# A change to a kernel

A Trainium2 kernel in Tile. Each change is traced through the code before it is run; then its result is given, and at the end why.

## The inputs

From the reference program:

~~~python
D_MODEL = 2048
BATCH = 1
SEQ = 256
DEPTH = 2
N_A = DEPTH // 2
N_B = DEPTH - N_A
EPS = 1e-6
D_FF = 4 * D_MODEL
GLA_HEADS = 4
GLA_DK = (D_MODEL // 2) // GLA_HEADS
GLA_DV = D_MODEL // GLA_HEADS
GLA_GATE_RANK = 16
GLA_GATE_TAU = 16.0
GLA_CHUNK = 64
GLA_QK = GLA_HEADS * GLA_DK
GLA_VV = GLA_HEADS * GLA_DV
GLA_IN = 2 * GLA_QK + 2 * GLA_VV + GLA_GATE_RANK
SWA_HEAD_DIM = 64
SWA_Q_HEADS = D_MODEL // SWA_HEAD_DIM
SWA_KV_HEADS = SWA_Q_HEADS // 8
SWA_GROUP = SWA_Q_HEADS // SWA_KV_HEADS
SWA_WINDOW = 128
SWA_BLOCK = 128
kernel_name = "yoco_gla_swa_sink_hybrid"
_drawn_inputs = setup_inputs
def setup_inputs(seed: int = 0) -> dict:
    key = jax.random.key(seed)
    ks = jax.random.split(key, 20)
    n = jax.random.normal
    f = jnp.float32
    D = D_MODEL
    kvw = SWA_KV_HEADS * SWA_HEAD_DIM
    return {
        "x": n(ks[0], (BATCH, SEQ, D), f),
        "norm_mix": 1.0 + 0.02 * n(ks[1], (DEPTH, D), f),
        "norm_mlp": 1.0 + 0.02 * n(ks[2], (DEPTH, D), f),
        "mlp_w1": n(ks[3], (DEPTH, D, D_FF), f) * D ** -0.5,
        "mlp_w2": n(ks[4], (DEPTH, D_FF, D), f) * D_FF ** -0.5,
        "a_w_in": n(ks[5], (N_A, D, GLA_IN), f) * D ** -0.5,
        "a_w_g2": n(ks[6], (N_A, GLA_GATE_RANK, GLA_QK), f) * GLA_GATE_RANK ** -0.5,
        "a_b_g": 0.1 * n(ks[7], (N_A, GLA_QK), f),
        "a_g_o": 1.0 + 0.02 * n(ks[8], (N_A, GLA_DV), f),
        "a_w_o": n(ks[9], (N_A, GLA_VV, D), f) * GLA_VV ** -0.5,
        "kv_norm": 1.0 + 0.02 * n(ks[10], (D,), f),
        "kv_w_k": n(ks[11], (D, kvw), f) * D ** -0.5,
        "kv_w_v": n(ks[12], (D, kvw), f) * D ** -0.5,
        "kv_g_k": 1.0 + 0.02 * n(ks[13], (SWA_HEAD_DIM,), f),
        "b_w_q": n(ks[14], (N_B, D, SWA_Q_HEADS * SWA_HEAD_DIM), f) * D ** -0.5,
        "b_g_q": 1.0 + 0.02 * n(ks[15], (N_B, SWA_HEAD_DIM), f),
        "b_sinks": 0.5 * n(ks[16], (N_B, SWA_Q_HEADS), f),
        "b_w_o": n(ks[17], (N_B, SWA_Q_HEADS * SWA_HEAD_DIM, D), f) * D ** -0.5,
    }
def setup_inputs(seed=0):
    import zlib
    import numpy as np
    out = dict(_drawn_inputs(seed))
    spreads = {}
    factors = {'a_g_o': 5.132, 'kv_norm': 8.0, 'kv_g_k': 8.0, 'b_g_q': 8.0, 'b_sinks': 34.54}
    for name, (base, spread) in spreads.items():
        noise = np.random.default_rng([zlib.crc32(name.encode()), seed]).standard_normal(out[name].shape)
        drawn = base * np.exp(spread * noise) if base else spread * noise
        out[name] = __import__('jax').numpy.asarray(drawn.astype(out[name].dtype))
    for name, factor in factors.items():
        out[name] = (out[name] * factor).astype(out[name].dtype)
    return out
~~~

## The kernel

This version passes the check below. Parts that the changes do not touch are left out, as marked.

~~~python
from contextlib import ExitStack
import concourse.bass as bass
import concourse.tile as tile
from concourse import mybir
from concourse.masks import make_identity
from concourse._compat import with_exitstack
F32 = mybir.dt.float32
F32R = mybir.dt.float32r
I32 = mybir.dt.int32
AF = mybir.ActivationFunctionType
ALU = mybir.AluOpType
AX = mybir.AxisListType
PSUM = bass.MemoryType.PSUM
P = 128
T = 256
NT = T // P
D = 2048
KT = D // P
C = 512
NC4 = D // C
EPS = 1e-6
H = 4
DK = 256
DV = 512
RANK = 16
TAU = 16.0
GLR0 = 6144
LEVELS = (64, 32, 16, 8, 4, 2, 1)
HD = 64
NEG = -1.0e30
WS = 3
WHL = 4
WPRI = 60
QPRI = 100
LV = 2
WARM = 11
# ... lines 37 to 42 stand in the diff
@with_exitstack
def yoco_kernel(ctx: ExitStack, tc: tile.TileContext, x, norms, mlp_w1, mlp_w2, a_w_in, w_glr, w_gate, a_g_o, a_w_o,
                kv_w_k, kv_w_v, kv_g_k, b_w_q, b_g_q, b_sinks, b_w_o, out):
    nc = tc.nc
    const = ctx.enter_context(tc.tile_pool(name="const", bufs=1))
    xp = ctx.enter_context(tc.tile_pool(name="xp", bufs=NC4))
    actp = ctx.enter_context(tc.tile_pool(name="actp", bufs=8))
    wp = ctx.enter_context(tc.tile_pool(name="wp", bufs=2))
    sm = ctx.enter_context(tc.tile_pool(name="sm", bufs=2))
    ps = {tag: ctx.enter_context(tc.tile_pool(name=f"ps_{tag}", bufs=n, space=PSUM))
          for tag, n in (("tp", 2), ("ms", 2), ("acc", 4))}
    def bank(shape, tag, dtype=F32):
        return ps[tag].tile(shape, dtype, name=tag, tag=tag)
    def small():
        return bank([P, C], "ms")
    due, now = {}, [0]
    def later(n, fn):
        due.setdefault(now[0] + n, []).append(fn)
    def tick():
        now[0] += 1
        for fn in due.pop(now[0], ()):
            fn()
    def mm(o, l, r, start=True, stop=True, **kw):
        nc.tensor.matmul(o, lhsT=l, rhs=r, start=start, stop=stop, **kw)
# ... lines 67 to 73 left out
    with tc.high_priority(offset=WPRI):
        nc.scalar.dma_start(out=gT, in_=norms)
    G_MIX0, G_MIX1, G_MLP0, G_MLP1, G_KV = (gT[:, KT * i:KT * (i + 1)] for i in range(5))
    idle = bank([P, P], "ms")
    for _ in range(WARM):
        mm(idle, ones, ones)
    warm = const.tile([P, 1], F32, name="warm")
    nc.scalar.copy(out=warm, in_=ones[:, 0:1])
    mhalf = const.tile([P, 8], F32, name="mhalf")
    nc.gpsimd.memset(mhalf, -0.5)
    def halve(ws, o=C, n=2, between=None):
        whs = [wp.tile([P, 2, C], F32R, name="wh", tag="wh", bufs=WHL) for _ in range(2)]
        wl = wp.tile([P, 4, C], F32R, name="wl", tag="wl", bufs=WS)
        with tc.high_priority(offset=WPRI):
            for k in range(0, 4, n):
                wh = whs[k // 2]
                js, ks = slice(k % 2, k % 2 + n), slice(k, k + n)
                with ExitStack() as order:
                    if between:
                        for ins in between(k):
                            order.enter_context(tc.issue_after(ins.ins))
                    w = ws[k // 2] if isinstance(ws, list) else ws[:, ks, :o]
                    h = nc.scalar.copy(out=wh[:, js, :o], in_=w)
                    l = nc.vector.tensor_sub(out=wl[:, ks, :o], in0=w, in1=wh.bitcast(F32)[:, js, :o])
                if between:
                    last[:] = h, l
        return [(whs[k // 2][:, k % 2], wl[:, k]) for k in range(4)]
    def split_w(parts, step=4, queue=nc.sync, between=None):
        ws = wp.tile([P, 4, C], F32, name="ws", tag="ws", bufs=WS)
        with tc.high_priority(offset=WPRI):
# ... lines 104 to 112 left out
    def piece(w, col, n=C):
        return lambda kq: [w[kq * C:(kq + 1) * C, col:col + n]]
    def gemm_mov(src, act, evac, step=4):
        accs = []
        def run(kq):
            if kq == 0:
                accs.extend(bank([P, C], "acc") for _ in range(NT))
            halves = split_w(src(kq), step)
            ah, al, _ = act[kq]
            for k in range(4):
                wh, wl = halves[k]
                for t in reversed(range(NT)):
                    tt = slice(t * P, (t + 1) * P)
                    st, sp = kq == 0 and k == 0, kq == 3 and k == 3
                    mm(accs[t], ah[:, k, tt], wh, st, False, skip_group_check=True)
                    mm(accs[t], ah[:, k, tt], wl, False, False, skip_group_check=True)
                    mm(accs[t], al[:, k, tt], wh, False, sp, skip_group_check=True)
                if k == 1:
                    tick()
            tick()
            if kq == 3:
                for t in reversed(range(NT)):
                    evac(t, accs[t])
        return run
    def gemm_sta(src, act, evac, widths=(P, P, P, P), step=4, first=(nc.sync,)):
        nf = len(widths)
        accs = []
        def run(kq):
            if kq == 0:
                accs.extend(bank([P, 2, T], "acc") for _ in range((nf + 1) // 2))
            halves = split_w(src(kq), step, *(() if kq else first))
            ah, al, _ = act[kq]
            for k in range(4):
                wh, wl = halves[k]
                for f in range(nf):
                    st, sp = kq == 0 and k == 0 and f % 2 == 0, kq == 3 and k == 3
                    o = accs[f // 2][:widths[f], f % 2, :]
                    fs = slice(f * P, f * P + widths[f])
                    mm(o, wh[:, fs], ah[:, k], st, False, skip_group_check=True)
                    mm(o, wl[:, fs], ah[:, k], False, False, skip_group_check=True)
                    mm(o, wh[:, fs], al[:, k], False, sp, skip_group_check=True)
                if k == 1:
                    tick()
            tick()
            if kq == 3:
                for b, acc in enumerate(accs):
                    evac(b, acc)
        return run
    wide_tags = [("acc",) * 4, ("tp", "ms", "tp", "ms")]
    def gemm_wide(src, act, evac, last=False):
# ... lines 163 to 165 left out
        def run(kq):
            if kq == 0:
                accs.extend(bank([P, 2, T], tag) for tag in tags)
            halves = split_w(src(kq))
            ah, _, a = act[kq]
            order = [(k, f) for k in range(4) for f in range(4)]
            if kq == 0:
                order = [(k, 2 * h + f) for h in range(2) for k in range(4) for f in range(2)]
            if last and kq == 3:
                order = [(k, f) for f in range(4) for k in range(4)]
            for i, (k, f) in enumerate(order):
                wh, wl = (w[:, f * P:(f + 1) * P] for w in halves[k])
                mm(accs[f].rearrange("p u t -> p (u t)"), wh, a[:, k].rearrange("p u t -> p (u t)"),
                   kq == 0 and k == 0, False, skip_group_check=True)
                mm(accs[f][:, 1], wl, ah[:, k], False, kq == 3 and k == 3, skip_group_check=True)
                if i == 7:
                    tick()
                if last and kq == 3 and k == 3:
                    evac(f, accs[f])
            tick()
            if kq == 3 and not last:
# ... lines 187 to 192 stand in the diff
    def new_act():
        a = actp.tile([P, 4, 2, T], F32R, name="act", tag="act")
        return a[:, :, 0], a[:, :, 1], a
    def scaled(act, kt, src, gcol):
        ah, al, _ = act
        h = nc.scalar.activation(out=ah[:, kt], in_=src, func=AF.Copy, scale=gcol)
        l = nc.vector.scalar_tensor_tensor(out=al[:, kt], in0=src, scalar=gcol, in1=ah.bitcast(F32)[:, kt],
                                           op0=ALU.mult, op1=ALU.subtract)
        return h, l
    def rsqrt(o, v, src, mul, n):
        nc.vector.tensor_scalar(out=v, in0=src, scalar1=mul, scalar2=EPS, op0=ALU.mult, op1=ALU.add)
        nc.gpsimd.tensor_tensor(out=o, in0=v, in1=mhalf[:, :n], op=ALU.pow)
    def along(rb, r):
        pt = small()
        for t in range(NT):
            rw = sm.tile([P, P], F32, name="rw", tag="rw")
            nc.vector.tensor_scalar(out=rw, in0=ones, scalar1=r[:, t:t + 1], scalar2=None, op0=ALU.mult)
            mm(pt[:, t * P:(t + 1) * P], rw, ident)
        nc.scalar.copy(out=rb, in_=pt[:, :T])
    def twice(rb):
        return rb.rearrange("p (o n) -> p o n", o=1).broadcast_to([P, 2, T])
    xt = [xp.tile([P, 4, T], F32, name="xt", tag="xt") for c in range(NC4)]
    act0 = []
    def load_x(c):
        for k in range(0, 4, 2):
            r = c * C + k * P
            with tc.high_priority(offset=WPRI):
                nc.sync.dma_start(out=xt[c][:, k:k + 2], in_=x[r:r + 2 * P].rearrange("(k p) t -> p k t", p=P))
        act0.append(new_act())
        if c:
            for kt in range(4):
                scaled_x(c, kt)
    def scaled_x(c, kt):
        return scaled(act0[c], kt, xt[c][:, kt], G_MIX0[:, c * 4 + kt:c * 4 + kt + 1])
    def scaled_x0(k):
        if k % 2 == 0:
            with ExitStack() as order:
                for ins in last:
                    order.enter_context(tc.issue_after(ins.ins))
                scaled_x(0, k)
                last[:] = scaled_x(0, k + 1)
        return last
    last = []
    rstd = sm.tile([P, NT], F32, name="rstd", tag="rstd")
    rb = sm.tile([P, T], F32, name="rb", tag="rb")
    ga = ExitStack()
    gp = ga.enter_context(tc.tile_pool(name="gp", bufs=1))
    wx0 = gp.tile([P, 2, C], F32, name="wx0")
    ss, rbq = wx0[:, 0].rearrange("p (a t) -> p a t", a=2), wx0[:, 1, :T]
    rb4, rbq4 = (a.rearrange("p (o t n) -> p o t n", o=1, t=NT).broadcast_to([P, 2, NT, P]) for a in (rb, rbq))
    sqx = []
    def square_x(c):
        if c % 2 == 0:
            sqx.append(actp.tile([P, 2, 4, T], F32, name="sqx", tag="act"))
# ... lines 247 to 266 left out
    g2 = ga.enter_context(tc.tile_pool(name="g2", bufs=2))
# ... lines 268 to 285 left out
    wgh = gp.tile([P, 1024], F32R, name="wgh")
# ... lines 287 to 291 left out
        nc.scalar.copy(out=wgh, in_=wg)
        nc.vector.tensor_sub(out=wgl, in0=wg, in1=wgh.bitcast(F32))
    def glr(acc, n):
        ws = wp.tile([P, KT, P], F32, name="ws", tag="ws", bufs=WS)
        nc.sync.dma_start(out=ws, in_=w_glr.rearrange("(k p) n -> p k n", p=P))
        for j in range(2):
            js = slice(8 * j, 8 * j + 8)
            wh = wp.tile([P, 8, P], F32R, name="wh", tag="wh", bufs=WHL)
# ... lines 300 to 338 left out
        nc.scalar.copy(out=two(bT[c2 // 2], c2 % 2), in_=bp)
    def half(a, s, first, width):
        if width:
            o, ot, last = (0, s, [1, s]) if first else (s, -s, [1, s])
        else:
            o, ot, last = s - 1, 1, [0, s]
# ... lines 345 to 347 left out
        m = g2.tile([P, 2, 4 * P], F32, name="mlev", tag="mlev")
# ... lines 349 to 384 left out
        m = g2.tile([P, NT, 4, P], F32, name="mlev", tag="mlev")
# ... lines 386 to 398 left out
    w_in = a_w_in[0]
    def gemm_k(c, step=4, first=(nc.sync,)):
        def evac_k(b, acc):
            def scale():
                nc.vector.tensor_mul(out=two(kTt[c], b), in0=acc.rearrange("p c (t n) -> p c t n", t=NT), in1=rb4)
            later(7 if c == 0 else 1, scale)
        return gemm_sta(piece(w_in, 1024 + c * C), act0, evac_k, step=step, first=first)
    def gemm_q(c):
        def evac_q(b, acc):
            nc.vector.tensor_mul(out=two(qT[c], b), in0=acc.rearrange("p c (t n) -> p c t n", t=NT), in1=rbq4)
        return gemm_sta(piece(w_in, c * C), act0, evac_q)
    def levels(hp, n):
        later(4, lambda: diag(hp))
        for i, s in enumerate(LEVELS):
            later(n + 2 * i, lambda s=s: level(s, hp))
        later(n + 2 * len(LEVELS), lambda: cross(hp))
    run = gemm_k(0, step=1, first=(nc.scalar, scaled_x0))
    for c in range(NC4):
        load_x(c)
        if c == NC4 - 1:
            rstd_x()
        run(c)
    later(3, load_gate)
    glr(bank([P, 2, T], "tp"), 3)
    for hh in range(2):
        for t in range(NT):
            later(6 + 2 * hh + t, lambda t=t, hh=hh: gate(t, hh))
    for c2 in range(4):
        later(CS + c2, lambda c2=c2: cumsum(c2))
    go_all(gemm_q(0))
    levels(0, CS - 6)
    go_all(gemm_k(1))
    go_all(gemm_q(1))
    levels(1, 1)
    vs, gs = {}, {}
    def mix(h, t, act):
        op = bank([P, DV], "ms")
        if t == 0:
            mm(op, AT[:, 0, h], vs[h, 0])
        else:
            mm(op, AT[:, 2, h], vs[h, 0], True, False)
            mm(op, AT[:, 1, h], vs[h, 1], False, True)
        junk = sm.tile([P, C], F32, name="junk", tag="junk", bufs=1)
        ov = sm.tile([P, 2], F32, name="ov", tag="ov")
        nc.scalar.activation(out=junk, in_=op, func=AF.Square, accum_out=ov[:, 0:1])
        rsqrt(ov[:, 1:2], ov[:, 0:1], ov[:, 0:1], 1.0 / DV, 1)
        og = g2.tile([P, DV], F32, name="og", tag="og")
        nc.vector.scalar_tensor_tensor(out=og, in0=op, scalar=ov[:, 1:2], in1=gs[h, t], op0=ALU.mult, op1=ALU.mult)
        oh = g2.tile([P, DV], F32R, name="oh", tag="oh")
        ol = g2.tile([P, DV], F32R, name="ol", tag="ol")
        nc.scalar.copy(out=oh, in_=og)
        nc.gpsimd.tensor_sub(out=ol, in0=og, in1=oh.bitcast(F32))
        def flip():
            tt = slice(0, P) if t == 0 else slice(T - 1, P - 1, -1)
            for src, dst in ((oh, act[0]), (ol, act[1])):
                tp = bank([P, 4, P], "tp", F32R)
                for k in range(4):
# ... lines 456 to 461 stand in the diff
        us = []
        for c in cs:
            if b == 0:
                xh[c] = new_act()
            u = g2.tile([P, 2, T], F32, name="xu", tag="oh")
            for j in range(2):
                kt = 2 * b + j
                nc.vector.scalar_tensor_tensor(out=u[:, j], in0=xt[c][:, kt], scalar=G_MIX0[:, c * 4 + kt:c * 4 + kt + 1],
                                               in1=rb, op0=ALU.mult, op1=ALU.mult)
            ah, al, _ = xh[c]
            nc.scalar.copy(out=ah[:, bs], in_=u)
            nc.vector.tensor_sub(out=al[:, bs], in0=u, in1=ah.bitcast(F32)[:, bs])
            us.append(u)
        if cs[0]:
            return
        if b == 0:
            pair = actp.tile([P, 2, 2, 4, P], F32R, name="cmb", tag="act")
# ... lines 479 to 539 stand in the diff
        for t in range(NT):
            vs[h, t] = g2.tile([P, DV], F32, name="v", tag="v", bufs=4)
            gs[h, t] = g2.tile([P, DV], F32, name="g", tag="g", bufs=4)
        x11, x21, x12, x22 = vs[h, 0], vs[h, 1], gs[h, 0], gs[h, 1]
# ... lines 544 to 582 stand in the diff
            acto[h] = new_act()
        mix(h, t, acto[h])
    for h in range(H):
        def evac_v(t, acc, h=h):
            v = g2.tile([P, DV], F32, name="v", tag="v", bufs=4)
            nc.scalar.activation(out=v, in_=acc, func=AF.Copy, scale=rstd[:, t:t + 1])
            vs[h, t] = v
        def evac_r(t, acc, h=h):
            g = g2.tile([P, DV], F32, name="g", tag="g", bufs=4)
            nc.scalar.activation(out=g, in_=acc, func=AF.Silu, scale=rstd[:, t:t + 1])
            nc.gpsimd.tensor_mul(out=g, in0=g, in1=go)
            gs[h, t] = g
        if h < 2:
            if h == 2 - 1:
                for n, fn in ((6, (0, 0, 1)), (8, (1, 0, 1)), (11, (0, 2)), (12, (1, 2)), (13, (0, 3)), (14, (1, 3))):
                    later(n, lambda fn=fn: normed(*fn))
            go_all(gemm_mov(piece(w_in, 2048 + h * C), act0, evac_v))
            go_all(gemm_mov(piece(w_in, 4096 + h * C), act0, evac_r))
        else:
            seven_vr(h)
        for t in range(NT):
            later(2 + t, lambda h=h, t=t: mix_head(h, t))
    xs = [None] * NC4
    def turn_x(c):
        tps = [bank([P, 4, P], "tp") for _ in range(NT)]
        for t in range(NT):
            src = xt[c][:, :, :P]
            if t:
                src = g2.tile([P, 4, P], F32, name="xr", tag="og")
                nc.scalar.copy(out=src, in_=xt[c][:, :, T - 1:P - 1:-1])
            for k in range(4):
                nc.tensor.transpose(out=tps[t][:, k, :], in_=src[:, k], identity=ident)
        xs[c] = xp.tile([P, NT, C], F32, name="xs", tag="xt")
        for t in range(NT):
            nc.scalar.copy(out=xs[c][:, t], in_=tps[t].rearrange("p k n -> p (k n)"))
    def back(c, b):
        tp = bank([P, 2, NT, P], "tp")
        for j in range(2):
            for t in range(NT):
                nc.tensor.transpose(out=tp[:, j, t], in_=xs[c][:, t, (2 * b + j) * P:(2 * b + j + 1) * P],
                                    identity=ident)
        return tp.rearrange("p j t n -> p j (t n)")
    def operands(acts, gains, c, b):
        tp = back(c, b)
        for a, g in zip(acts, gains):
            if b == 0:
                a[c] = new_act()
# ... lines 630 to 636 stand in the diff
                return
            junk = sm.tile([P, C], F32, name="junk", tag="junk", bufs=1)
            nc.scalar.activation(out=junk, in_=xs[c][:, t], func=AF.Square, accum_out=sq[:, t, c:c + 1])
# ... lines 640 to 646 stand in the diff
        return (sm.tile([P, NT, NC4], F32, name="sq", tag="sq"), sm.tile([P, NT], F32, name="rstd", tag="rstd"))
    def rstd_of(r, sq):
# ... lines 649 to 658 stand in the diff
        for c, kq in ((0, 0), (0, 1), (1, 0), (1, 1), (0, 2), (1, 2)):
            runs[c](kq)
        assert not due
# ... lines 662 to 673 stand in the diff
        mp = mx.enter_context(tc.tile_pool(name="mp", bufs=2))
        rb = sm.tile([P, T], F32, name="rb", tag="rb")
        later(RS + 2, lambda: along(rb, r))
        rb2 = twice(rb)
        sq, nr = new_norm() if gains else (None, None)
        acts = [{} for _ in gains]
        wide_tags.sort()
        vs = [mp.tile([P, C], F32, name=f"v{n}", bufs=1) for n in range(2)]
        def pause():
            pt = small()
            for i in range(2):
                mm(pt[:, i:i + 1], ident, ones[:, 0:1])
        def new_ops():
            pairs = [actp.tile([P, 2, 2, 4, P], F32R, name="ops", tag="act") for _ in range(2)]
            return [t[:, i] for t in pairs for i in range(2)] + \
                [mp.tile([P, 2, 4, P], F32R, name=f"op{i}", bufs=1) for i in range(3)]
        def combine(op, odd, uf):
            ua, ub = (uf[c] for c in sorted(uf)[-2:]) if odd else (uf[max(uf)], None)
            def half(i, a):
                nc.scalar.copy(out=op[i][:, 0], in_=a)
# ... lines 694 to 698 left out
            if not odd:
                half(0, ua[:, :, :P])
                half(6, less(ua[:, :, :P], ua[:, :, P:]))
                return
            e = less(ua[:, :, P:], ub[:, :, P:])
            s = less(ua[:, :, :P], e)
            half(4, e)
            half(2, less(ub[:, :, :P], s))
            half(5, s)
            half(1, ub[:, :, :P])
            half(3, ub[:, :, P:])
        def seven(w, n, op, us, g, final, acts, gains, sq, nr):
            c0, c1 = 2 * n, 2 * n + 1
            x11, x21, x12, x22 = (xs[c][:, t] for c in (c0, c1) for t in range(NT))
            v = vs[n]
            def block(i, j):
                return w[i * C:(i + 1) * C, (c0 + j) * C:(c0 + j + 1) * C]
            def load(pool, tag, bufs, i, j):
                ws = pool.tile([P, 4, C], F32, name=tag, tag=tag, bufs=bufs)
                with tc.high_priority(offset=WPRI):
                    nc.sync.dma_start(out=ws, in_=block(i, j).rearrange("(k p) n -> p k n", p=P))
                return ws
            def more(ws, i, j):
                with tc.high_priority(offset=WPRI):
                    nc.gpsimd.dma_start(out=ws, in_=block(i, j).rearrange("(k p) n -> p k n", p=P), accum_op=ALU.add)
            banks = {}
            def use(b):
                if b in banks:
                    return banks[b], False
                banks[b] = bank([P, C], {"D": "tp", "E": "ms", "F": "ms"}.get(b, "acc"))
                return banks[b], True
            def product(b, o, ws):
                p, st = use(b)
                halves = halve(ws)
                for k in range(4):
                    wh, wl = halves[k]
                    mm(p, op[o][:, 0, k], wh, st and k == 0, False, skip_group_check=True)
                    mm(p, op[o][:, 0, k], wl, False, False, skip_group_check=True)
                    mm(p, op[o][:, 1, k], wh, False, k == 3, skip_group_check=True)
                tick()
                return p
            def plain(i, j, b0, b1, apart=False):
                halves = split_w([block(i, j)])
                ah, al, _ = us[i]
                ps_ = [use(b) for b in (b0, b1)]
                order = [(k, t) for k in range(4) for t in range(NT)]
                for n, (k, t) in enumerate(sorted(order, key=lambda kt: kt[1]) if apart else order):
                    wh, wl = halves[k]
                    p, st = ps_[t]
                    tt = slice(t * P, (t + 1) * P)
                    mm(p, ah[:, k, tt], wh, st and k == 0, False, skip_group_check=True)
                    mm(p, ah[:, k, tt], wl, False, False, skip_group_check=True)
                    mm(p, al[:, k, tt], wh, False, k == 3, skip_group_check=True)
                    if n % 4 == 3:
                        tick()
            add = lambda o, p: nc.vector.tensor_add(out=o, in0=p, in1=o)
            sub = lambda o, p: nc.vector.tensor_sub(out=o, in0=o, in1=p)
# ... lines 756 to 782 left out
            b12 = load(wp, "ws", WS, 0, 1)
# ... lines 784 to 794 left out
            b21 = load(wp, "ws", WS, 1, 0)
# ... lines 796 to 803 left out
        for g in range(4):
            w = w2[g * D:(g + 1) * D]
            seven_of = 0 if g == 3 and not gains else 2
            us, op, uf = {}, None, {}
            later(1 if g else RS + 5, pause)
            for c in range(NC4):
# ... lines 810 to 814 left out
                def evac_u(f, acc, c=c, ms=ms):
# ... lines 816 to 824 left out
                    bs = slice(f - 1, f + 1)
                    nc.vector.scalar_tensor_tensor(out=m, in0=m, scalar=0.0, in1=rb2, op0=ALU.max, op1=ALU.mult)
                    nc.scalar.activation(out=uf[c][:, bs], in_=m, func=AF.Square)
                    if c >= seven_of:
                        ah, al, _ = us[c]
# ... lines 830 to 855 left out
        nc.scalar.copy(out=xt[c][:, 2 * b:2 * b + 2], in_=back(c, b))
    (actk, actq), rstd = mlp(mlp_w1[0], mlp_w2[0], actm, rm, (G_KV, G_MIX1))
    sa = ExitStack()
    sp = sa.enter_context(tc.tile_pool(name="sp", bufs=1))
    s2 = sa.enter_context(tc.tile_pool(name="s2", bufs=2))
# ... lines 861 to 888 left out
    def head_norm(acc, n, t):
        sq = s2.tile([P, n, HD], F32, name="hsq", tag="hsq")
# ... lines 891 to 895 left out
    def flip(src, n, dst):
        for i in range(0, n, 4):
            tp = bank([P, 4, P], "tp", F32R)
# ... lines 899 to 912 left out
        nc.scalar.copy(out=khl[:, 0], in_=kn2)
# ... lines 914 to 917 left out
    acta = [None] * 4
# ... lines 919 to 928 left out
            q = s2.tile([P, 8, P], F32R, name="qTt", tag="qTt")
# ... lines 930 to 947 left out
    def softmax(g, t, sc):
        f = qTs[g, t][1]
        st = s2.tile([P, 4, 8], F32, name="st", tag="st")
        nmx, es, su, rd = (st[:, i] for i in range(4))
        nc.vector.tensor_reduce(out=nmx, in_=sc, axis=AX.X, op=ALU.max)
# ... lines 953 to 955 left out
        nc.gpsimd.tensor_sub(out=es, in0=nmx, in1=nsink[:, 8 * g:8 * g + 8])
        for h in range(8):
            nc.scalar.activation(out=sc[:, h], in_=sc[:, h], func=AF.Exp, bias=nmx[:, h:h + 1], scale=f[:, h:h + 1],
                                 accum_out=su[:, h:h + 1])
        nc.scalar.activation(out=es, in_=es, func=AF.Exp)
        nc.vector.tensor_add(out=rd, in0=su, in1=es)
        nc.vector.reciprocal(out=rd, in_=rd)
        nc.vector.tensor_mul(out=sc, in0=sc, in1=st[:, 3].rearrange("p (b o) -> p b o", o=1).broadcast_to([P, 8, P]))
    def masked(t, sc):
        scp = sc.rearrange("p (a f) n -> p f a n", f=2)
        pos = []
        for f in range(2):
            tp = bank([P, 4, P], "tp")
            for p in range(4):
                nc.tensor.transpose(out=tp[:, p, :], in_=scp[:, f, p], identity=ident)
            po = s2.tile([P, 4, P], F32, name="po", tag="po")
            if t == 0:
                nc.scalar.copy(out=po, in_=tp)
                pos.append(((po, 0),))
            else:
                pv = s2.tile([P, 4, P], F32, name="pv", tag="pv")
                for o, m in ((po, ownT), (pv, prevT)):
                    nc.vector.tensor_mul(out=o, in0=tp, in1=rows(m, 4))
                pos.append(((po, 1), (pv, 0)))
        return pos
    def weighted(g, t, pos):
        if acta[g] is None:
            acta[g] = new_act()
        ah, al, _ = acta[g]
        ops = bank([P, 4, P], "ms")
        for f in range(2):
            for i, (p, w) in enumerate(pos[f]):
                mm(ops[f * HD:(f + 1) * HD], vv[:, w, g], p, i == 0, i == t)
        tt = slice(t * P, (t + 1) * P)
        nc.scalar.copy(out=ah[:, :, tt], in_=ops)
        nc.vector.tensor_sub(out=al[:, :, tt], in0=ops, in1=ah.bitcast(F32)[:, :, tt])
    def attend(g):
        sc, pos = {}, {}
        def a(t):
            sc[t] = s2.tile([P, 8, P], F32, name="sc", tag="sc")
            scores(g, t, sc[t])
            softmax(g, t, sc[t])
        def b(t):
            pos[t] = masked(t, sc[t])
        for t in range(NT):
            sa_, sb_, sc_ = (x[t] for x in (ATT if g < 3 else ATT_LAST))
            later(sa_, lambda t=t: a(t))
            later(sb_, lambda t=t: b(t))
            later(sc_, lambda t=t: weighted(g, t, pos[t]))
# ... lines 1005 to 1011 stand in the diff
        "b_w_q", "b_g_q", "b_sinks", "b_w_o"]
_OUTS = [((D, T), "float32")]
def _layout(inputs):
    import numpy as _np
    r = {k: _np.asarray(v) for k, v in inputs.items()}
    x = r["x"][0]
    r["x"] = _np.concatenate([x[:P], x[:P - 1:-1]]).T
    norms = _np.concatenate([r["norm_mix"], r["norm_mlp"], r["kv_norm"][None]])
    r["norms"] = norms.reshape(5 * KT, P).T
    r["w_glr"], r["w_gate"] = _np.zeros((D, P), x.dtype), _np.zeros((P, H * DK), x.dtype)
    for i in range(3):
        r["w_glr"][:, 32 * i:32 * i + RANK] = r["a_w_in"][0][:, GLR0:]
        r["w_gate"][32 * i:32 * i + RANK] = r["a_w_g2"][0]
    r["w_gate"][96] = r["a_b_g"][0]
    return {n: _np.ascontiguousarray(r[n]) for n in _INS}
def kernel(**inputs):
# ... lines 1028 to 1034 left out
    for name, a in _layout(inputs).items():
        arrays[f"in_{name}_dram"] = a
        args.append(nc.dram_tensor(f"in_{name}_dram", a.shape, _mybir.dt.from_np(a.dtype), kind="ExternalInput").ap())
    for i, (shape, dtype) in enumerate(_OUTS):
        dt = _mybir.dt.from_np(_np.dtype(dtype))
        args.append(nc.dram_tensor(f"out_{i}_dram", shape, dt, kind="ExternalOutput").ap())
# ... lines 1041 to 1043 left out
    return _np.ascontiguousarray(r.results[0]["out_0_dram"].T)[None]
~~~

## The check

Each version is built for the chip and then run in the instruction-level simulator with its race detector on. The run must end, and the outputs must be finite and agree with the reference within bounds. A version can fail by a data race, a semaphore race, a deadlock, NaN or inf, wrong values, a read of memory that it has not written, or a refusal by the build. The simulator fills memory that was never written with NaN and refuses most reads of bytes that still belong to an earlier tile. Tile gives a tile its slot at its first write; tiles of one tag take their slots in the order in which the code first writes them, while other ready work may be reordered; a deadlock over slots is found when the kernel is built. The race detector takes semaphore waits and drains, with what follows from them, as order. Queue order serves between TensorE's matmuls and transposes, except in the row-tile case below; on another engine it does not order a compute instruction's write after an earlier compute instruction's read, whatever the distance. It also counts as data races, when nothing orders them, two engines on one PSUM bank and 32-partition quadrant, reads included; two matmuls from different row tiles of one tiling mode into one bank and quadrant; and two Pool instructions in which different Q7 cores both read or both write the same 16 partitions, the cores being counted from each operand's start partition. A wait on an engine's compute instruction covers its earlier compute instructions. Most reads of SBUF or PSUM bytes last written under another tensor's name are refused, padding included.

## Change 1, to the kernel above

~~~diff
--- before.py
+++ after.py
@@ -37,6 +37,7 @@
 CS = 13
 RS = 4
 MX = 2
+COMB = (1, 3)
 SQ = (3, 2)
 ATT = (5, 3), (10, 8), (11, 10)
 ATT_LAST = (5, 3), (10, 8), (11, 10)
@@ -187,6 +188,82 @@
                 for f in range(4):
                     evac(f, accs[f])
         return run
+    class Seven:
+        def __init__(self, block, act, es, wx):
+            self.at, self.act, self.wx, self.banks = block, act, wx, {}
+            self.e5, self.s2, self.s4, self.e7 = ([o[:, 0], o[:, 1]] for o in es)
+        def block(self, i, j):
+            return self.at(i, j).rearrange("(k p) n -> p k n", p=P)
+        def use(self, b):
+            if b in self.banks:
+                return self.banks[b], False
+            self.banks[b] = bank([P, C], "tp" if b == "D" else "acc")
+            return self.banks[b], True
+        def load(self, i, j):
+            ws = wp.tile([P, 4, C], F32, name="ws", tag="ws", bufs=WS)
+            with tc.high_priority(offset=WPRI):
+                nc.sync.dma_start(out=ws, in_=self.block(i, j))
+            return ws
+        def load_x(self, i, j, more=True):
+            with tc.high_priority(offset=WPRI):
+                for n in range(2):
+                    o, a = self.wx[n], self.block(i, j)[:, 2 * n:2 * n + 2]
+                    if more:
+                        nc.gpsimd.dma_start(out=o, in_=a, accum_op=ALU.add)
+                    else:
+                        nc.sync.dma_start(out=o, in_=a)
+        def token(self, c, t):
+            return [a[:, :, t * P:(t + 1) * P] for a in self.act[c][:2]]
+        def product(self, b, o, ws):
+            p, st = self.use(b)
+            halves = halve(ws)
+            for k in range(4):
+                wh, wl = halves[k]
+                mm(p, o[0][:, k], wh, st and k == 0, False, skip_group_check=True)
+                mm(p, o[0][:, k], wl, False, False, skip_group_check=True)
+                mm(p, o[1][:, k], wh, False, k == 3, skip_group_check=True)
+            tick()
+            return p
+        def plain(self, i, j, b0, b1):
+            halves = halve(self.load(i, j))
+            ps_ = [self.use(b) for b in (b0, b1)]
+            for k in range(4):
+                wh, wl = halves[k]
+                for t in range(NT):
+                    p, st = ps_[t]
+                    a, l = self.token(i, t)
+                    mm(p, a[:, k], wh, st and k == 0, False, skip_group_check=True)
+                    mm(p, a[:, k], wl, False, False, skip_group_check=True)
+                    mm(p, l[:, k], wh, False, k == 3, skip_group_check=True)
+                if k % 2:
+                    tick()
+        def run(self, after):
+            self.load_x(0, 0, False)
+            p = self.product("A", self.token(0, 0), self.wx)
+            self.load_x(0, 1)
+            after["p1"](p)
+            self.plain(2, 1, "E", "F")
+            y = self.load(1, 1)
+            self.product("E", self.s4, y)
+            b12 = self.load(0, 1)
+            with tc.high_priority(offset=WPRI):
+                nc.vector.tensor_add(out=b12, in0=b12, in1=y)
+            after["p7"](self.product("C", self.e7, b12))
+            self.plain(3, 1, "E", "F")
+            after["ef"](self.banks["E"], self.banks["F"])
+            p = self.product("D", self.e5, self.wx)
+            self.load_x(1, 1)
+            after["p5"](p)
+            self.plain(2, 0, "A", "C")
+            self.plain(3, 0, "A", "C")
+            after["p56"](self.product("D", self.s2, self.wx))
+            b21 = self.load(1, 0)
+            with tc.high_priority(offset=WPRI):
+                for n in range(2):
+                    nc.vector.tensor_add(out=self.wx[n], in0=self.wx[n], in1=b21[:, 2 * n:2 * n + 2])
+            self.product("A", self.token(1, 0), b21)
+            after["a"](self.banks["A"])
+            after["c"](self.product("C", self.token(1, 1), self.wx))
     def go_all(run):
         for kq in range(4):
             run(kq)
@@ -456,6 +533,16 @@
                     nc.tensor.transpose(out=tp[:, k, :], in_=src[:, k * P:(k + 1) * P], identity=identr)
                 nc.scalar.copy(out=dst[:, :, tt], in_=tp.bitcast(F32))
         later(MX, flip)
+    def combinations(os, bs, us, es, sf):
+        ua, ub = us
+        sub = lambda o, i, j: nc.vector.tensor_sub(out=o, in0=i, in1=j)
+        sub(es[:, 0], ua[:, :, P:], ub[:, :, P:])
+        sub(es[:, 1], ua[:, :, :P], es[:, 0])
+        sub(sf[:, 0], ub[:, :, :P], es[:, 1])
+        sub(sf[:, 1], ua[:, :, :P], ua[:, :, P:])
+        for o, e in zip(os, (es[:, 0], es[:, 1], sf[:, 0], sf[:, 1])):
+            nc.scalar.copy(out=o[:, 0, bs], in_=e)
+            sub(o[:, 1, bs], e, o.bitcast(F32)[:, 0, bs])
     xh, comb = {}, {}
     def normed(b, *cs):
         bs = slice(2 * b, 2 * b + 2)
@@ -479,61 +566,10 @@
             comb["es"] = [pair[:, i] for i in range(2)] + \
                 [g2.tile([P, 2, 4, P], F32R, name="cmb1", tag="mlev"),
                  wgh.rearrange("p (a k n) -> p a k n", a=2, k=4)]
-        ua, ub = us
-        es, sf = (g2.tile([P, 2, 2, P], F32, name="xe", tag="ol") for _ in range(2))
-        sub = lambda o, i, j: nc.vector.tensor_sub(out=o, in0=i, in1=j)
-        sub(es[:, 0], ua[:, :, P:], ub[:, :, P:])
-        sub(es[:, 1], ua[:, :, :P], es[:, 0])
-        sub(sf[:, 0], ub[:, :, :P], es[:, 1])
-        sub(sf[:, 1], ua[:, :, :P], ua[:, :, P:])
-        for o, e in zip(comb["es"], (es[:, 0], es[:, 1], sf[:, 0], sf[:, 1])):
-            nc.scalar.copy(out=o[:, 0, bs], in_=e)
-            sub(o[:, 1, bs], e, o.bitcast(F32)[:, 0, bs])
+        combinations(comb["es"], bs, us, *(g2.tile([P, 2, 2, P], F32, name="xe", tag="ol") for _ in range(2)))
     def seven_vr(h):
-        banks = {}
-        def use(b):
-            if b in banks:
-                return banks[b], False
-            banks[b] = bank([P, C], "tp" if b == "D" else "acc")
-            return banks[b], True
-        def block(i, j):
-            c = (2048, 4096)[j] + h * C
-            return w_in[i * C:(i + 1) * C, c:c + C].rearrange("(k p) n -> p k n", p=P)
-        def load(i, j):
-            ws = wp.tile([P, 4, C], F32, name="ws", tag="ws", bufs=WS)
-            with tc.high_priority(offset=WPRI):
-                nc.sync.dma_start(out=ws, in_=block(i, j))
-            return ws
-        def load_x(i, j, queue=nc.gpsimd, **kw):
-            with tc.high_priority(offset=WPRI):
-                for n in range(2):
-                    queue.dma_start(out=wx[n], in_=block(i, j)[:, 2 * n:2 * n + 2], **kw)
-        def token(c, t):
-            return [a[:, :, t * P:(t + 1) * P] for a in xh[c][:2]]
-        e5, s2, s4, e7 = ([o[:, 0], o[:, 1]] for o in comb["es"])
-        def product(b, o, ws):
-            p, st = use(b)
-            halves = halve(ws)
-            for k in range(4):
-                wh, wl = halves[k]
-                mm(p, o[0][:, k], wh, st and k == 0, False, skip_group_check=True)
-                mm(p, o[0][:, k], wl, False, False, skip_group_check=True)
-                mm(p, o[1][:, k], wh, False, k == 3, skip_group_check=True)
-            tick()
-            return p
-        def plain(i, j, b0, b1):
-            halves = halve(load(i, j))
-            ps_ = [use(b) for b in (b0, b1)]
-            for k in range(4):
-                wh, wl = halves[k]
-                for t in range(NT):
-                    p, st = ps_[t]
-                    a, l = token(i, t)
-                    mm(p, a[:, k], wh, st and k == 0, False, skip_group_check=True)
-                    mm(p, a[:, k], wl, False, False, skip_group_check=True)
-                    mm(p, l[:, k], wh, False, k == 3, skip_group_check=True)
-                if k % 2:
-                    tick()
+        wx = [wx0, g2.tile([P, 2, C], F32, name="wx1", tag="mlev")]
+        z = Seven(lambda i, j: w_in[i * C:(i + 1) * C, (2048, 4096)[j] + h * C:][:, :C], xh, comb["es"], wx)
         add = lambda o, i, j: nc.vector.tensor_add(out=o, in0=i, in1=j)
         sub = lambda o, i, j: nc.vector.tensor_sub(out=o, in0=i, in1=j)
         v = g2.tile([P, C], F32, name="vp", tag="vp", bufs=1)
@@ -544,39 +580,18 @@
         def silu(g):
             nc.scalar.activation(out=g, in_=g, func=AF.Silu)
             nc.gpsimd.tensor_mul(out=g, in0=g, in1=go)
-        wx = [wx0, g2.tile([P, 2, C], F32, name="wx1", tag="mlev")]
-        load_x(0, 0, nc.sync)
-        p = product("A", token(0, 0), wx)
-        load_x(0, 1, accum_op=ALU.add)
-        nc.scalar.mul(out=v, in_=p, mul=-1.0)
-        plain(2, 1, "E", "F")
-        y = load(1, 1)
-        product("E", s4, y)
-        b12 = load(0, 1)
-        with tc.high_priority(offset=WPRI):
-            nc.vector.tensor_add(out=b12, in0=b12, in1=y)
-        p = product("C", e7, b12)
-        nc.scalar.copy(out=x22, in_=p)
-        plain(3, 1, "E", "F")
-        p = product("D", e5, wx)
-        load_x(1, 1, accum_op=ALU.add)
-        nc.scalar.copy(out=x21, in_=p)
-        plain(2, 0, "A", "C")
-        plain(3, 0, "A", "C")
-        add(v, product("D", s2, wx), v)
-        add(x12, banks["E"], v)
-        silu(x12)
-        sub(x22, v, x22)
-        add(x22, banks["F"], x22)
-        silu(x22)
-        sub(x21, x21, v)
-        b21 = load(1, 0)
-        with tc.high_priority(offset=WPRI):
-            for n in range(2):
-                nc.vector.tensor_add(out=wx[n], in0=wx[n], in1=b21[:, 2 * n:2 * n + 2])
-        product("A", token(1, 0), b21)
-        nc.scalar.copy(out=x11, in_=banks["A"])
-        add(x21, product("C", token(1, 1), wx), x21)
+        ef = []
+        def p56(p):
+            add(v, p, v)
+            add(x12, ef[0], v)
+            silu(x12)
+            sub(x22, v, x22)
+            add(x22, ef[1], x22)
+            silu(x22)
+            sub(x21, x21, v)
+        z.run({"p1": lambda p: nc.scalar.mul(out=v, in_=p, mul=-1.0), "p7": lambda p: nc.scalar.copy(out=x22, in_=p),
+               "ef": lambda e, f: ef.extend((e, f)), "p5": lambda p: nc.scalar.copy(out=x21, in_=p), "p56": p56,
+               "a": lambda p: nc.scalar.copy(out=x11, in_=p), "c": lambda p: add(x21, p, x21)})
     acto = [None] * H
     def mix_head(h, t):
         if t == 0:
@@ -630,7 +645,7 @@
             for j in range(2):
                 kt = 2 * b + j
                 scaled(a[c], kt, tp[:, j], g[:, c * 4 + kt:c * 4 + kt + 1])
-    def add_to(c, acts, gains, sq, r):
+    def add_to(c, acts, gains, sq, r, last=NC4 - 1):
         def evac(t, acc):
             nc.vector.tensor_add(out=xs[c][:, t], in0=acc, in1=xs[c][:, t])
             if not gains:
@@ -640,7 +655,7 @@
             if t == 0:
                 for b in range(2):
                     later(1 + b, lambda b=b: operands(acts, gains, c, b))
-                if c == NC4 - 1:
+                if c == last:
                     later(1, lambda: rstd_of(r, sq))
         return evac
     def new_norm():
@@ -649,10 +664,11 @@
         v = sm.tile([P, 2, NT], F32, name="rv", tag="rv")
         nc.vector.tensor_reduce(out=v[:, 0], in_=sq, axis=AX.X, op=ALU.add)
         rsqrt(r, v[:, 1], v[:, 0], 1.0 / D, NT)
-    def residual(w, act, gains, first=False):
+    def residual(w, act, gains, first=False, room=None):
         sq, r = new_norm()
         acts = [{} for _ in gains]
-        runs = [gemm_mov(piece(w, c * C), act, add_to(c, acts, gains, sq, r)) for c in range(NC4)]
+        evacs = [add_to(c, acts, gains, sq, r, 2 if room else 3) for c in range(NC4)]
+        runs = [gemm_mov(piece(w, c * C), act, evacs[c]) for c in range(NC4)]
         if first:
             for c in range(2):
                 later(1 + 2 * c, lambda c=c: turn_x(c))
@@ -662,12 +678,51 @@
         if first:
             for c in (2, 3):
                 later(c, lambda c=c: turn_x(c))
+        es = []
+        if room:
+            for b in range(2):
+                later(COMB[b], lambda b=b: combine_act(es, act, b, room))
         for c, kq in ((0, 3), (1, 3)):
             runs[c](kq)
-        for c in (2, 3):
-            go_all(runs[c])
+        if not room:
+            for c in (2, 3):
+                go_all(runs[c])
+            return acts, r
+        v, wx = room["v"](), room["wx"]()
+        x11, x21, x12, x22 = (xs[c][:, t] for c in (2, 3) for t in range(NT))
+        add = lambda o, p: nc.vector.tensor_add(out=o, in0=p, in1=o)
+        sub = lambda o, p: nc.vector.tensor_sub(out=o, in0=o, in1=p)
+        def p56(p):
+            add(v, p)
+            evacs[3](1, v)
+            evacs[3](0, v)
+            sub(x21, v)
+        def last(p):
+            evacs[2](1, p)
+            evacs[2](0, zs.banks["A"])
+        zs = Seven(lambda i, j: w[i * C:(i + 1) * C, (2 + j) * C:(3 + j) * C], act, es, wx)
+        zs.run({"p1": lambda p: nc.scalar.mul(out=v, in_=p, mul=-1.0), "p7": lambda p: sub(x22, p),
+                "ef": lambda e, f: (add(x12, e), add(x22, f)), "p5": lambda p: add(x21, p), "p56": p56,
+                "a": lambda p: None, "c": last})
         return acts, r
-    (actm,), rm = residual(a_w_o[0], acto, (G_MLP0,), True)
+    def combine_act(es, act, b, room):
+        bs = slice(2 * b, 2 * b + 2)
+        if not es:
+            pair = actp.tile([P, 2, 2, 4, P], F32R, name="cmb", tag="act")
+            es.extend([pair[:, i] for i in range(2)] + room["es"]())
+        us = []
+        for c in range(2):
+            u = room["u"]()
+            nc.vector.tensor_add(out=u, in0=act[c][0].bitcast(F32)[:, bs], in1=act[c][1].bitcast(F32)[:, bs])
+            us.append(u)
+        combinations(es, bs, us, *(room["e"]() for _ in range(2)))
+    (actm,), rm = residual(a_w_o[0], acto, (G_MLP0,), True, {
+        "v": lambda: g2.tile([P, C], F32, name="vp", tag="vp", bufs=1),
+        "wx": lambda: [wx0, g2.tile([P, 2, C], F32, name="wx1", tag="mlev")],
+        "es": lambda: [g2.tile([P, 2, 4, P], F32R, name="cmb1", tag="mlev"),
+                       wgh.rearrange("p (a k n) -> p a k n", a=2, k=4)],
+        "u": lambda: g2.tile([P, 2, T], F32, name="xu", tag="oh"),
+        "e": lambda: g2.tile([P, 2, 2, P], F32, name="xe", tag="ol")})
     ga.close()
     def mlp(w1, w2, act, r, gains):
         mx = ExitStack()
@@ -1005,7 +1060,12 @@
     for g in range(4):
         go_all(gemm_mov(piece(b_w_q[0], g * C), actq, evac_q2(g)))
         attend(g)
-    (actm,), rm = residual(b_w_o[0], acta, (G_MLP1,))
+    (actm,), rm = residual(b_w_o[0], acta, (G_MLP1,), False, {
+        "v": lambda: s2.tile([P, C], F32, name="vp", tag="hsq"),
+        "wx": lambda: [s2.tile([P, 2, C], F32, name="wx", tag="sc") for _ in range(2)],
+        "es": lambda: [s2.tile([P, 2, 4, P], F32R, name="cmb1", tag="qTt") for _ in range(2)],
+        "u": lambda: s2.tile([P, 2, T], F32, name="xu", tag="po"),
+        "e": lambda: s2.tile([P, 2, 2, P], F32, name="xe", tag="pv")})
     sa.close()
     mlp(mlp_w1[1], mlp_w2[1], actm, rm, ())
 _INS = ["x", "norms", "mlp_w1", "mlp_w2", "a_w_in", "w_glr", "w_gate", "a_g_o", "a_w_o", "kv_w_k", "kv_w_v", "kv_g_k",
~~~

### Trace

1. Inventory.
- `COMB = (1, 3)` is a pair of tick offsets.
- `class Seven` holds the seven-product scheme once in `seven_vr`. It uses PSUM "acc" (A, E, F, C) and "tp" (D), tag "ws", and the list `wx`.
- `combinations` is the operand arithmetic moved out of `normed`.
- `seven_vr` now calls `Seven` with callbacks.
- `add_to` gains `last`.
- `residual` gains `room`: columns 2 and 3 go through `Seven`, with operands made by `combine_act`.
- Two calls supply rooms. The first uses g2 tags "vp", "mlev", "oh", "ol", plus `wx0` and `wgh`. The second uses s2 tags "hsq", "sc", "qTt", "po", "pv".

2. `Seven` against the removed body. The load/product order is the same: load_x(0,0), A, load_x(0,1), p1, plain(2,1), y, E, b12, C, p7, plain(3,1), D, load_x(1,1), p5, plain(2,0), plain(3,0), D, b21, A, C. `load_x(…, False)` goes to `nc.sync`; the others use `nc.gpsimd` with `accum_op=ALU.add`, an accumulate from GpSimd, which the Trainium skill's DMA page ties to SWDGE. In `seven_vr`, E and F are only stored at "ef" and read in `p56`, as before. The block slice `[..., 4096 + 3*512:][:, :C]` gives columns 5632..6143, as before.

3. Does the algebra hold when accumulating into a residual? Let S = B11+B12+B22.
- P1 = A11·B11, P5 = (A21−A22)(B11+B12), and bank D ends as P5+P2 with P2 = (A11−A21+A22)S. So v = P5+P2−P1.
- x12 gets E+v. Its A11 coefficient is S−B11−B22 = B12, A21 gives B11+B12−S+B22 = 0, A22 gives 0, and A12 gives B22.
- x22 gets −P7+F+v with P7 = (A11−A21)(B12+B22): A11 gives 0, A21 gives B12, A22 gives B22.
- x21 gets P5−v+C, where C holds P7 + A22(S+B21). A11 gives B11−S+B12+B22 = 0, A21 gives S−B12−B22 = B11, A22 gives B21.
- x11 gets A.
In `residual`, `sub(x22, p)`, `add(x12, e)`, `add(x22, f)`, `add(x21, p)`, `evacs[3]` on v, `sub(x21, v)` and `evacs[2]` perform exactly these sums. "p7" reads C before `plain(2, 0, "A", "C")` adds to it, and "p5" reads D before P2; Tile orders each read against the next matmul.

4. Which half goes where? `x11, x21, x12, x22` runs over c in (2, 3), then t: xs[2][:,0], xs[2][:,1], xs[3][:,0], xs[3][:,1]. Weight columns `(2 + j) * C` match j = 0 and 1. Weight rows i match act[i]. Indices agree.

5. Operands of `combine_act`. Twelve ticks pass and `assert not due` holds before it is scheduled, so flips and attention have been issued. It runs at tick 1 (b=0) and tick 3 (b=1). Runs (0,3) and (1,3) give four ticks, so both are written before `Seven(...)` unpacks `es`, which then holds 2+2 entries. u = ah + al by VectorE, both SBUF inputs on partition 0. b=0 writes k 0..1 and b=1 writes k 2..3, covering every k that `product` reads, high and low parts alike. F32R operands come from `nc.scalar.copy` or a VectorE subtraction into F32R, as elsewhere.

6. `turn_x(2)` and `turn_x(3)` fall at ticks 2 and 3, before "p7" first touches xs[3]. At tick 3 `turn_x(3)` was appended first; either order is harmless, the buffers being different.

7. Slots in the first room. "mlev" has two slots: new cmb1 takes one, wx1 the other. The older cmb1 and wx1 end with `seven_vr(3)`, whose last reads need nothing from the residual. The new wx1 is first written after cmb1 in code order, so its high-priority DMA cannot take the slot first. "oh" holds two u, "ol" holds es and sf; the b=1 pair waits only for b=0's combination. `wgh` and `wx0` are fixed tiles whose earlier readers Tile tracks. Sizes: [P,2,4,P] and [P,2,C] are 4 KiB like `mlev`; u and e are 2 KiB like `oh`. No growth.

8. Second room. "sc" [P,8,P] is 4 KiB, equal to wx; "qTt" [P,8,P] is 4 KiB, equal to cmb1, two of two slots; "po" and "pv" are 2 KiB, equal to xu and xe. v is 2 KiB under "hsq", whose full set of n values stands in left-out lines; `[P, n, HD]` with n=8 is also 2 KiB. Attention's last callbacks, at offsets up to 11, fall inside the twelve ticks. Each new tile is wholly written under its own name before reading.

9. Does "act" with eight slots deadlock? Four acto, the cmb pair, then actm[0], actm[1] and actm[3] make eight. actm[2] is the ninth. It is created by `operands` after `evacs[2](0, …)`, which follows the last matmul on acto; acto[2] ends at `plain(2, 0)` and acto[3] at `plain(3, 0)`. A slot is free by then. In the second residual actq ends with the g=3 projection, so the same count holds. Closed without a cycle.

10. PSUM. Runs 0 and 1 use four "acc" banks and are evacuated by `evac(t, accs[t])`; Seven then takes A, E, F and C, exactly four. D takes one of two "tp". `operands` for c=1 runs before D exists; for c=3 it is scheduled in `p56`, after `add(v, p)`, D's last reader. Even an overlap would leave the second bank. Into the mlp the late `operands` has the same one- and two-tick offsets that c=3 had before.

11. Normalisation order. `evacs[3]` runs t=1 then t=0, then `evacs[2]` likewise; `last` is 2, so `rstd_of` is queued after all of `sq[:, t, c]` has been written. The mlp reads act[2] in run(2), after four ticks, while operands(2) finishes by tick 2. The mlp's left-out lines are not relied on beyond the printed `gemm_wide` order.

12. Names. `Seven`'s methods close over `bank`, `halve`, `wp`, `mm`, `tick`. The local `def last(p)` in `residual` hides the list only there; `halve` uses the outer list, and only when `between` is given. `zs` is bound before its callback runs. `combine_act` is defined before the first call. The s2 lambdas run before `sa.close()`, the g2 ones before `ga.close()`.

13. Precision. The new sums use the same three-term F32R split with fp32 accumulation. They add modest cancellation ahead of a sharpened softmax, of the kind `seven_vr` already adds upstream. The bounds are not printed, so this stays a small risk.

14. Weighing. No fault was found. The riskiest new access is the ninth "act" tile, closed by acto's last reads coming in `Seven.run` before `after["c"]`. Next come the shared "mlev" slots, closed by code order of first writes. The forecast is a pass, with the residual risk in numerical sensitivity and unseen lines.

Verdict before the run: it passes the check (chance of passing: 83 in 100).

### Result

The version passed the check. It also gave the right result on a Trainium2 chip.

## Why change 1 passed

A near version read memory that it had not written, or went out of bounds:

~~~text
RuntimeError: Attempt to read data for sbuf tensor sq_2914 (id: 348) accessed memory that's partially uninitialized
~~~

From that version to this one:

~~~diff
--- before.py
+++ after.py
@@ -646,5 +646,5 @@
                 kt = 2 * b + j
                 scaled(a[c], kt, tp[:, j], g[:, c * 4 + kt:c * 4 + kt + 1])
-    def add_to(c, acts, gains, sq, r):
+    def add_to(c, acts, gains, sq, r, last=NC4 - 1):
         def evac(t, acc):
             nc.vector.tensor_add(out=xs[c][:, t], in0=acc, in1=xs[c][:, t])
@@ -656,5 +656,5 @@
                 for b in range(2):
                     later(1 + b, lambda b=b: operands(acts, gains, c, b))
-                if c == NC4 - 1:
+                if c == last:
                     later(1, lambda: rstd_of(r, sq))
         return evac
@@ -668,5 +668,5 @@
         sq, r = new_norm()
         acts = [{} for _ in gains]
-        evacs = [add_to(c, acts, gains, sq, r) for c in range(NC4)]
+        evacs = [add_to(c, acts, gains, sq, r, 2 if room else 3) for c in range(NC4)]
         runs = [gemm_mov(piece(w, c * C), act, evacs[c]) for c in range(NC4)]
         if first:
~~~

The version passes the check and gave the right result on a Trainium2 chip. The likeliest break was the normalisation statistic. `rstd_of` reduces all of `sq` with `nc.vector.tensor_reduce(out=v[:, 0], in_=sq, ...)`, and each `evac` fills one column through `accum_out=sq[:, t, c:c + 1]`.

`Seven.run` finishes column 3 first: `p56` calls `evacs[3](1, v)` and `evacs[3](0, v)`, while `evacs[2]` runs only from `"c": last`, after two more products. The line `if c == last:`, with `2 if room else 3`, ties the reduction to column 2, the last one written. Since `p56` takes t=1 before t=0, and `last` does too, all columns of both tokens are written by then.

The near version kept `if c == NC4 - 1:`. There `evacs[3](0, v)` queued `rstd_of` one tick ahead, so it was issued at the `tick()` closing `self.product("A", self.token(1, 0), b21)`, before `after["c"]`. Column 2 of `sq` was then unwritten, which fits "partially uninitialized" on `sq_2914`. The message names `sq` but no instruction, so which of the two `residual` calls it was is not shown; the first to run is likely.

The deciding rule, that a read of unwritten bytes is refused, comes from the message; the order of writes comes from the code.

The trace in hindsight. The forecast was right. Step 11 decided it: `last` is 2 and "`rstd_of` is queued after all of `sq[:, t, c]` has been written". Step 14 ranked the ninth "act" tile and the "mlev" slots as riskier, though the near version broke at `sq`.

The recounts hold: six runs of two ticks make twelve; four `acto`, `cmb` and three `actm` make eight.

Step 8 rested on left-out lines for the "hsq" shape, and step 11 partly on the order of runs in `mlp`. The pass settles the slot, space and precision doubts of steps 7, 8, 9 and 13 for this check; the chip run also gave the right values.

To carry over. When a change reorders which column finishes last, check every trigger tied to a fixed column index, such as a reduction queued at `c == NC4 - 1`, against the new order of writes to the buffer it reads.
